# Ordering of the Vector engine's scratch tile in the gated branch accumulation

A Trainium2 kernel in raw Bass, reviewed for correctness before it was run.

## The reference

~~~python
import math
import jax, jax.numpy as jnp
from jax import lax
import numpy as np
D_MODEL = 1024
BATCH = 1
SEQ = 512
DEPTH = 2
RW_HEADS = 8
RW_HEAD_DIM = 64
RW_W = RW_HEADS * RW_HEAD_DIM
DECAY_LORA = 64
ICLR_LORA = 64
GATE_LORA = 128
LNX_EPS = 64e-5
RW_COLS = 3 * RW_W + DECAY_LORA + ICLR_LORA + GATE_LORA
POOL_GROUPS = 4
POOL_W = 512
POOL_GW = POOL_W // POOL_GROUPS
POOL_WINDOWS = (2, 4, 8, 16)
POOL_MAXW = 16
CONV_W = 512
CONV_K = 3
ATT_HQ = 8
ATT_HKV = 2
ATT_G = ATT_HQ // ATT_HKV
ATT_HD = 64
ATT_WINDOW = 128
ATT_BLOCK = 128
ROPE_THETA = 10000.0
ATT_COLS = (ATT_HQ + 2 * ATT_HKV) * ATT_HD
N_BRANCH = 4
GATE_COLS = N_BRANCH * D_MODEL
IN_COLS = RW_COLS + POOL_W + 3 * CONV_W + ATT_COLS + GATE_COLS
IN_SPLITS = (RW_COLS, RW_COLS + POOL_W, RW_COLS + POOL_W + 3 * CONV_W, RW_COLS + POOL_W + 3 * CONV_W + ATT_COLS)
D_FF = ((8 * D_MODEL // 3 + 255) // 256) * 256
NORM_EPS = 1e-6
kernel_name = 'hybrid_gated_parallel_block'
def rms_norm(x, g):
    xf = x.astype(jnp.float32)
    y = xf * lax.rsqrt(jnp.mean(xf * xf, axis=-1, keepdims=True) + NORM_EPS)
    return (y * g.astype(jnp.float32)).astype(x.dtype)
def token_shift(u):
    return jnp.pad(u, ((0, 0), (1, 0), (0, 0)))[:, :-1]
def wkv7_scan(r, decay, k, v, kk, a):
    b, s, h, n = r.shape
    def step(state, inp):
        r_t, w_t, k_t, v_t, kk_t, a_t = inp
        s_kk = jnp.einsum('bhij,bhj->bhi', state, kk_t)
        state = (state * w_t[:, :, None, :]
                 - s_kk[..., None] * (kk_t * a_t)[:, :, None, :]
                 + v_t[..., None] * k_t[:, :, None, :])
        y_t = jnp.einsum('bhij,bhj->bhi', state, r_t)
        return state, y_t
    xs = tuple(jnp.moveaxis(t, 1, 0) for t in (r, decay, k, v, kk, a))
    state0 = jnp.zeros((b, h, n, n), jnp.float32)
    _, ys = lax.scan(step, state0, xs)
    return jnp.moveaxis(ys, 0, 1)
def rwkv7_mixer(p, mu, w_decay_up, w0, a_up, a0, g_up, k_k, k_a, r_k, lnx_g, lnx_b):
    dt = p.dtype
    b, s, _ = p.shape
    p = p.astype(jnp.float32)
    p = p + (token_shift(p) - p) * mu.astype(jnp.float32)
    r, k, v, wd, ad, gd = jnp.split(
        p, [RW_W, 2 * RW_W, 3 * RW_W, 3 * RW_W + DECAY_LORA, 3 * RW_W + DECAY_LORA + ICLR_LORA], axis=-1)
    w = -jax.nn.softplus(-(w0 + jnp.tanh(wd) @ w_decay_up)) - 0.5
    decay = jnp.exp(-jnp.exp(w))
    a = jax.nn.sigmoid(a0 + ad @ a_up)
    g = jax.nn.sigmoid(gd) @ g_up
    heads = lambda t: t.reshape(b, s, RW_HEADS, RW_HEAD_DIM)
    kk = heads(k * k_k)
    kk = kk / jnp.maximum(jnp.sqrt(jnp.sum(kk * kk, axis=-1, keepdims=True)), 1e-12)
    k = k * (1.0 + (a - 1.0) * k_a)
    rh, kh, vh, ah = heads(r), heads(k), heads(v), heads(a)
    y = wkv7_scan(rh, heads(decay), kh, vh, kk, ah)
    mean = jnp.mean(y, axis=-1, keepdims=True)
    var = jnp.mean(jnp.square(y - mean), axis=-1, keepdims=True)
    y = ((y - mean) * lax.rsqrt(var + LNX_EPS)).reshape(b, s, RW_W) * lnx_g + lnx_b
    bonus = jnp.sum(rh * kh * r_k.astype(jnp.float32), axis=-1, keepdims=True) * vh
    y = y + bonus.reshape(b, s, RW_W)
    return (y * g).astype(dt)
def pool_mixer(u, pool_w, pool_scale):
    dt = u.dtype
    b, s, _ = u.shape
    uf = u.astype(jnp.float32)
    cs = jnp.cumsum(uf, axis=1)
    cs_pad = jnp.pad(cs, ((0, 0), (POOL_MAXW, 0), (0, 0)))
    t = jnp.arange(s)
    outs = []
    for gi, win in enumerate(POOL_WINDOWS):
        sl = slice(gi * POOL_GW, (gi + 1) * POOL_GW)
        lag = cs_pad[:, POOL_MAXW - win:POOL_MAXW - win + s, sl]
        count = jnp.minimum(t + 1, win).astype(jnp.float32)[None, :, None]
        outs.append((cs[..., sl] - lag) / count - uf[..., sl])
    z = jnp.stack(outs, axis=2)
    z = jnp.einsum('bsgc,gcd->bsgd', z, pool_w.astype(jnp.float32)).reshape(b, s, POOL_W)
    return (z * pool_scale.astype(jnp.float32)).astype(dt)
def causal_depthwise_conv(u, w):
    c = u.shape[-1]
    return lax.conv_general_dilated(
        u, w[:, None, :].astype(u.dtype), window_strides=(1,), padding=[(CONV_K - 1, 0)],
        dimension_numbers=('NWC', 'WIO', 'NWC'), feature_group_count=c)
def short_conv_mixer(p, conv_w):
    b_gate, c_gate, u = jnp.split(p, [CONV_W, 2 * CONV_W], axis=-1)
    return b_gate * causal_depthwise_conv(c_gate * u, conv_w)
def rope(x, positions):
    half = x.shape[-1] // 2
    inv = ROPE_THETA ** (-jnp.arange(half, dtype=jnp.float32) * 2.0 / x.shape[-1])
    ang = positions.astype(jnp.float32)[..., None] * inv
    cos, sin = jnp.cos(ang)[:, :, None, :], jnp.sin(ang)[:, :, None, :]
    x1, x2 = x[..., :half], x[..., half:]
    return jnp.concatenate([x1 * cos - x2 * sin, x2 * cos + x1 * sin], axis=-1)
def swa_sink_attention(p, positions, q_norm_g, k_norm_g, sinks):
    dt = p.dtype
    b, s, _ = p.shape
    q, k, v = jnp.split(p, [ATT_HQ * ATT_HD, (ATT_HQ + ATT_HKV) * ATT_HD], axis=-1)
    q = rope(rms_norm(q.reshape(b, s, ATT_HQ, ATT_HD), q_norm_g).astype(jnp.float32), positions)
    k = rope(rms_norm(k.reshape(b, s, ATT_HKV, ATT_HD), k_norm_g).astype(jnp.float32), positions)
    v = v.reshape(b, s, ATT_HKV, ATT_HD).astype(jnp.float32)
    nb = s // ATT_BLOCK
    qb = q.reshape(b, nb, ATT_BLOCK, ATT_HKV, ATT_G, ATT_HD)
    def with_prev(t):
        t = t.reshape(b, nb, ATT_BLOCK, ATT_HKV, ATT_HD)
        prev = jnp.pad(t, ((0, 0), (1, 0), (0, 0), (0, 0), (0, 0)))[:, :-1]
        return jnp.concatenate([prev, t], axis=2)
    kc, vc = with_prev(k), with_prev(v)
    scores = jnp.einsum('bnqkgd,bnjkd->bnkgqj', qb, kc) * (ATT_HD ** -0.5)
    qi = jnp.arange(ATT_BLOCK)[:, None] + ATT_BLOCK
    kj = jnp.arange(2 * ATT_BLOCK)[None, :]
    dist = qi - kj
    band = (dist >= 0) & (dist < ATT_WINDOW)
    has_prev = (jnp.arange(nb)[:, None, None] > 0) | (kj >= ATT_BLOCK)[None]
    mask = band[None] & has_prev
    scores = jnp.where(mask[None, :, None, None], scores, -jnp.inf)
    sink = sinks.astype(jnp.float32).reshape(ATT_HKV, ATT_G)[None, None, :, :, None, None]
    m = jnp.maximum(jnp.max(scores, axis=-1, keepdims=True), sink)
    e = jnp.exp(scores - m)
    probs = e / (jnp.sum(e, axis=-1, keepdims=True) + jnp.exp(sink - m))
    o = jnp.einsum('bnkgqj,bnjkd->bnqkgd', probs, vc).reshape(b, s, ATT_HQ * ATT_HD)
    return o.astype(dt)
def setup_inputs(seed: int = 0) -> dict:
    key = jax.random.key(seed)
    ks = jax.random.split(key, 32)
    f32 = jnp.float32
    nrm = lambda i, shape, scale: jax.random.normal(ks[i], shape, f32) * scale
    L = DEPTH
    x = jax.random.normal(ks[0], (BATCH, SEQ, D_MODEL), f32)
    offset = jax.random.randint(ks[1], (BATCH, 1), 0, 1024, dtype=jnp.int32)
    positions = offset + jnp.arange(SEQ, dtype=jnp.int32)[None, :]
    return {
        'x': x,
        'positions': positions,
        'norm1_g': 1.0 + nrm(2, (L, D_MODEL), 0.02),
        'w_in': nrm(3, (L, D_MODEL, IN_COLS), D_MODEL ** -0.5),
        'shift_mu': jax.random.uniform(ks[4], (L, RW_COLS), f32),
        'w_decay_up': nrm(5, (L, DECAY_LORA, RW_W), 0.1 * DECAY_LORA ** -0.5),
        'w0': jax.random.uniform(ks[6], (L, RW_W), f32, -5.0, -0.5),
        'a_up': nrm(7, (L, ICLR_LORA, RW_W), ICLR_LORA ** -0.5),
        'a0': nrm(8, (L, RW_W), 0.1),
        'g_up': nrm(9, (L, GATE_LORA, RW_W), GATE_LORA ** -0.5),
        'k_k': 0.85 + nrm(10, (L, RW_W), 0.05),
        'k_a': 1.0 + nrm(11, (L, RW_W), 0.05),
        'r_k': nrm(12, (L, RW_HEADS, RW_HEAD_DIM), 0.1),
        'lnx_g': 1.0 + nrm(13, (L, RW_W), 0.02),
        'lnx_b': nrm(14, (L, RW_W), 0.02),
        'w_rwkv_out': nrm(15, (L, RW_W, D_MODEL), RW_W ** -0.5),
        'pool_w': nrm(16, (L, POOL_GROUPS, POOL_GW, POOL_GW), POOL_GW ** -0.5),
        'pool_scale': 1.0 + nrm(17, (L, POOL_W), 0.1),
        'w_pool_out': nrm(18, (L, POOL_W, D_MODEL), POOL_W ** -0.5),
        'conv_w': nrm(19, (L, CONV_K, CONV_W), CONV_K ** -0.5),
        'w_conv_out': nrm(20, (L, CONV_W, D_MODEL), CONV_W ** -0.5),
        'q_norm_g': 1.0 + nrm(21, (L, ATT_HD), 0.02),
        'k_norm_g': 1.0 + nrm(22, (L, ATT_HD), 0.02),
        'sinks': nrm(23, (L, ATT_HQ), 1.0),
        'w_attn_out': nrm(24, (L, ATT_HQ * ATT_HD, D_MODEL), (ATT_HQ * ATT_HD) ** -0.5),
        'w_o': nrm(25, (L, D_MODEL, D_MODEL), D_MODEL ** -0.5),
        'norm2_g': 1.0 + nrm(26, (L, D_MODEL), 0.02),
        'w_ffn_gate': nrm(27, (L, D_MODEL, D_FF), D_MODEL ** -0.5),
        'w_ffn_up': nrm(28, (L, D_MODEL, D_FF), D_MODEL ** -0.5),
        'w_ffn_down': nrm(29, (L, D_FF, D_MODEL), D_FF ** -0.5),
    }
def reference(x, positions, norm1_g, w_in, shift_mu, w_decay_up, w0, a_up, a0, g_up, k_k, k_a, r_k,
              lnx_g, lnx_b, w_rwkv_out, pool_w, pool_scale, w_pool_out, conv_w, w_conv_out,
              q_norm_g, k_norm_g, sinks, w_attn_out, w_o, norm2_g, w_ffn_gate, w_ffn_up, w_ffn_down):
    b, s, d = x.shape
    for i in range(DEPTH):
        h = rms_norm(x, norm1_g[i])
        p = h @ w_in[i]
        p_rw, p_pool, p_conv, p_att, p_gate = jnp.split(p, IN_SPLITS, axis=-1)
        y_a = rwkv7_mixer(p_rw, shift_mu[i], w_decay_up[i], w0[i], a_up[i], a0[i], g_up[i],
                          k_k[i], k_a[i], r_k[i], lnx_g[i], lnx_b[i]) @ w_rwkv_out[i]
        y_b = pool_mixer(p_pool, pool_w[i], pool_scale[i]) @ w_pool_out[i]
        y_c = short_conv_mixer(p_conv, conv_w[i]) @ w_conv_out[i]
        y_d = swa_sink_attention(p_att, positions, q_norm_g[i], k_norm_g[i], sinks[i]) @ w_attn_out[i]
        gates = jax.nn.sigmoid(p_gate.astype(jnp.float32)).reshape(b, s, N_BRANCH, d).astype(x.dtype)
        mixed = (gates[:, :, 0] * y_a + gates[:, :, 1] * y_b
                 + gates[:, :, 2] * y_c + gates[:, :, 3] * y_d)
        x = x + mixed @ w_o[i]
        h = rms_norm(x, norm2_g[i])
        x = x + (jax.nn.silu(h @ w_ffn_gate[i]) * (h @ w_ffn_up[i])) @ w_ffn_down[i]
    return x
_drawn_inputs = setup_inputs
def setup_inputs(seed=0):
    import zlib
    import numpy as np
    out = dict(_drawn_inputs(seed))
    spreads = {}
    factors = {'w_decay_up': 8.0,
     'a0': 4.375,
     'k_k': 4.438,
     'k_a': 2.799,
     'lnx_g': 7.569,
     'lnx_b': 7.903,
     'q_norm_g': 8.0,
     'k_norm_g': 8.0,
     'sinks': 64.0,
     'norm2_g': 3.194}
    for name, (base, spread) in spreads.items():
        noise = np.random.default_rng([zlib.crc32(name.encode()), seed]).standard_normal(out[name].shape)
        drawn = base * np.exp(spread * noise) if base else spread * noise
        out[name] = __import__('jax').numpy.asarray(drawn.astype(out[name].dtype))
    for name, factor in factors.items():
        out[name] = (out[name] * factor).astype(out[name].dtype)
    return out
~~~

## The kernel before

This version failed with a data race:

~~~text
RaceCondition: Single-core race (core 0)
WRITE(workA_66) without proper synchronization with prior op READ(workA_66) which is DVE instruction #300, but this WRITE is only synchronized with DVE instructions through #299.
Prior Instruction I-3545 : DVE TensorTensor wait:S[acc_free]>=54 out=[dt.float32@mixed_60_set:[[4096, 128], [1, 512]]] in=[dt.float32@mixed_60_set:[[4096, 128], [1, 512]], dt.float32@workA_66_set+9728:[[12288, 128], [1, 512]]] op=AluOpType.add  update:S[mixed_ready]++1
Current Instruction I-3551 : DVE TensorTensor out=[dt.float32@workA_66_set+9728:[[12288, 128], [1, 512]]] in=[dt.float32@workA_66_set+9216:[[12288, 128], [1, 512]], dt.float32@acc3_set:[[512, 128], [1, 512]]] op=AluOpType.mult  update:S[acc_free]+=2
~~~

Parts that the change does not touch are left out, as marked.

~~~python
from contextlib import ExitStack
import math
import concourse.bass as bass
from concourse import mybir
F32 = mybir.dt.float32
F32R = mybir.dt.float32r
I32 = mybir.dt.int32
U8 = mybir.dt.uint8
ACT = mybir.ActivationFunctionType
ALU = mybir.AluOpType
AX = mybir.AxisListType.X
LAYERS = 2
SEQ = 512
D_MODEL = 1024
KT = D_MODEL // 128
RW_W = 512
IN_COLS = 8704
IN_TILES = IN_COLS // 128
CONV_T0 = (1792 + 512) // 128
POOL_T0 = 1792 // 128
ATT_T0 = (1792 + 512 + 1536) // 128
GATE_T0 = ATT_T0 + 768 // 128
CONV_K = 3
POOL_WINDOWS = (2, 4, 8, 16)
HEADS = 8
WINDOW = 128
CHUNK = 64
D_FF = 2816
FT = D_FF // 128
NORM_EPS = 1e-6
LNX_EPS = 64e-5
ROPE_THETA = 10000.0
MASKED = -1e30
TT = SEQ // 128
CB = 4
RING = 4
BRANCH_ORDER = (2, 1, 3, 0)
PROJ_TILES = GATE_T0
C_PROJ = PROJ_TILES * KT // CB
C_GROUP = (KT + 4) // CB
C_BRANCH = KT * C_GROUP
C_BEFORE_RWKV = C_PROJ + 3 * C_BRANCH
C_WO = C_BEFORE_RWKV + C_BRANCH
C_FFN = C_WO + KT * KT // CB
C_DOWN = C_FFN + 2 * FT * KT // CB
CHUNKS = C_DOWN + KT * FT // CB
BLOCKS = CHUNKS * CB
assert all(c % RING == 0 for c in (C_PROJ, C_BRANCH, C_BEFORE_RWKV, C_WO, C_FFN, C_DOWN, CHUNKS))
ACCS = 4
T_RW = 14
T_CONV = T_RW
T_POOL = T_CONV + 12
T_ATT = T_POOL + 4
T_MIX = PROJ_TILES
T_MIX_A = T_MIX + 2 * KT * 3
T_WO = T_MIX_A + 2 * KT
T_FFN = T_WO + KT
T_DOWN = T_FFN + 2 * FT
_c = 0
COL = {}
# ... lines 61 to 65 left out
PARAM_COLS = _c
_c = 0
CON = {}
# ... lines 69 to 72 left out
CONST_COLS = _c
_c = 0
MSK = {}
# ... lines 76 to 78 left out
MASK_COLS = _c
def hybrid_gated_parallel_block(nc, x_dram, pos_dram, w_dram, params_dram, consts_dram, masks_dram, out_dram):
    DECAY = math.exp(-0.5)
    scratch = nc.dram_tensor("scratch", (7, TT, 128, 4, 128), F32, kind="Internal").ap()
    SA, SR, SB, SK, SV, SG, SBON = range(7)
    with ExitStack() as ctx:
        at = [(nc.sbuf_base + 63) // 64 * 64]
        def place(name, shape, dt, offset=None):
            size = mybir.dt.size(dt)
            for n in shape[1:]:
                size *= n
            if offset is None:
                offset = at[0]
                at[0] += (size + 63) // 64 * 64
            assert offset + size <= nc.sbuf_usable_end, (name, offset + size)
            return nc.alloc_sbuf_tensor_at(name, list(shape), dt, offset=offset)
        xT = place("xT", [128, KT, SEQ], F32)
        consts = place("consts", [128, CONST_COLS], F32)
        masks = place("masks", [128, MASK_COLS], U8)
        params = place("params", [128, PARAM_COLS], F32)
        cosT = place("cosT", [128, SEQ], F32)
        sinT = place("sinT", [128, SEQ], F32)
        raw = place("raw", [128, RING, CB * 128], F32)
        w_hi = place("w_hi", [128, RING, CB * 128], F32R)
        w_lo = place("w_lo", [128, RING, CB * 128], F32R)
        h_hi = place("h_hi", [128, KT, SEQ], F32R)
        h_lo = place("h_lo", [128, KT, SEQ], F32R)
        mixed = place("mixed", [128, KT, SEQ], F32)
        state = place("state", [128, 2, 4, 64], F32)
        wc = place("wc", [128, 4, 8], F32)
        wcl = place("wcl", [128, 4, 2], F32)
        stat = place("stat", [128, 64], F32)
        one_minus_ka = place("one_minus_ka", [128, 4], F32)
        U = at[0]
        KB = 1024
        workA = place("workA", [128, 24, 512], F32, U)
        y3_hi = place("y3_hi", [128, 3, 4, SEQ], F32R, U + 48 * KB)
        y3_lo = place("y3_lo", [128, 3, 4, SEQ], F32R, U + 72 * KB)
        ya_hi = place("ya_hi", [128, 4, SEQ], F32R, U)
        ya_lo = place("ya_lo", [128, 4, SEQ], F32R, U + 8 * KB)
        workR = place("workR", [128, 40, 512], F32, U + 16 * KB)
        mx_hi = place("mx_hi", [128, KT, SEQ], F32R, U + 16 * KB)
        mx_lo = place("mx_lo", [128, KT, SEQ], F32R, U + 32 * KB)
        tmpN = place("tmpN", [128, 5, 512], F32, U + 48 * KB)
        hid_hi = place("hid_hi", [128, FT, SEQ], F32R, U)
        hid_lo = place("hid_lo", [128, FT, SEQ], F32R, U + 44 * KB)
        tmpF = place("tmpF", [128, 4, 512], F32, U + 88 * KB)
        acc = [ctx.enter_context(nc.psum_tensor(f"acc{i}", [128, 512], F32)) for i in range(ACCS)]
        aux = [ctx.enter_context(nc.psum_tensor(f"aux{i}", [128, 512], F32)) for i in range(4)]
        def con(name, w=None):
            c = CON[name]
            return consts[:, c:c + (w or 128)]
        def msk(name, i=0, w=128):
            c = MSK[name] + i * w
            return masks[:, c:c + w]
        def par(name, i=0):
            c = COL[name] + i
            return params[:, c:c + 1]
        def mat(name, i=0):
            c = COL[name] + 128 * i
            return params[:, c:c + 128]
        def W(i, n=512, off=0):
            return workA[:, :, :].rearrange("p s n -> p (s n)")[:, i * 512 + off:i * 512 + off + n]
        def R(i, n=512):
            return workR[:, :, :].rearrange("p s n -> p (s n)")[:, i * 512:i * 512 + n]
        def sems(names):
            made = {n: ctx.enter_context(nc.semaphore(n)) for n in names.split()}
            nums = [s.num for s in made.values()]
            assert max(nums) - min(nums) == len(nums) - 1
            return made, range(min(nums), max(nums) + 1)
        setup, _ = sems("const_loaded x_loaded pos_loaded out_stored setup_step angle_ready")
        L, layer_sems = sems(
            "param_loaded raw0 raw1 raw2 raw3 split_hi split_ready chunk_done acc_free "
            "sq1 ssq1 var1 root1 hf1 hh1 h1 sq2 ssq2 var2 root2 hf2 hh2 h2 "
            "vstep astep praw_ready lora_in_ready lora_done sig_done g_done L_ready Lprev_ready E_done "
            "kksq_ready kkssq_done kk_clamped kk_root rk_ready rk_done staged "
            "st_A st_R st_B st_K st_V st_G st_bonus "
            "cs_ready y_full y_hi_ready y_ready pool_raw pool_mm qraw_ready qsq_ready qssq_done qvar_ready "
            "qroot_ready qn_ready rot_done qk_ready v_turned v_ready vpad_ready "
            "scores_done scores_read negmax_ready exp_done probs_ready turned pt_a pt_v pv_done yd_hi_ready yd_ready "
            "gate_sig mixed_ready mx_hi_ready mx_ready sig_ffn hid_full hid_hi_ready hid_ready")
        S, scan_sems = sems(
            "in_AR in_B in_K in_V in_GB zeroed turned4 tokA_ready tokB_ready tokK_ready tokV_ready "
            "gramB gramB_ready gramT base_ready gramK gramK_ready tkv_done tkv_ready "
            "lx lx_ready lm lm_ready ma_done nma_ready blk_ready blk2_ready reff_mm reff_ready pt_mm pt_ready q_mm q_ready wcl_ready "
            "s_mm s_ready y_mm y_read mean_mm yc_ready var_mm yvar yroot yout_ready ya_hi_ready rstep")
        class Step:
            def __init__(self, eng, sem):
                self.eng, self.sem, self.n = eng, sem, 0
            def __call__(self, ins, by=1):
                ins.then_inc(self.sem, by)
                self.n += by
                self.eng.wait_ge(self.sem, self.n)
        def last_chunk(tile):
            if tile < PROJ_TILES:
                return 2 * tile + 2
            if tile < T_WO:
                g, second = divmod(tile - T_MIX, 2)
                return C_PROJ + C_GROUP * g + 2 + second
            if tile < T_FFN:
                return C_WO + 2 * (tile - T_WO) + 2
            if tile < T_DOWN:
                return C_FFN + 2 * (tile - T_FFN) + 2
            return C_DOWN + -(-(tile - T_DOWN + 1) * FT // CB)
        with nc.Block() as block:
            @block.sync
            def _(sp):
                sp.dma_start(consts[:, :], consts_dram).then_inc(setup["const_loaded"], 16)
                sp.dma_start(masks[:, :], masks_dram).then_inc(setup["const_loaded"], 16)
                sp.dma_start(xT[:, :, :], x_dram).then_inc(setup["x_loaded"], 16)
                sp.dma_start(W(0).bitcast(I32), pos_dram.rearrange("a s -> (a s)").partition_broadcast(128))\
                    .then_inc(setup["pos_loaded"], 16)
                sp.wait_ge(setup["x_loaded"], 16)
            @block.vector
            def _(dve):
                step = Step(dve, setup["setup_step"])
                dve.wait_ge(setup["const_loaded"], 32)
                dve.wait_ge(setup["pos_loaded"], 16)
                step(dve.tensor_copy(W(1), W(0).bitcast(I32)))
                step(dve.tensor_scalar(W(2), W(1), consts[:, CON["inv_freq"]:CON["inv_freq"] + 1], None, ALU.mult))
                c1 = 6.28125
                c2 = float(int((2 * math.pi - c1) * 2 ** 21)) / 2 ** 21
                c3 = 2 * math.pi - c1 - c2
                big = 1.5 * 2.0 ** 23
                for i, shift in ((3, 0.0), (4, 0.25)):
                    step(dve.tensor_scalar(W(5), W(2), 1 / (2 * math.pi), shift, ALU.mult, ALU.add))
                    step(dve.tensor_scalar(W(5), W(5), big, None, ALU.add))
                    step(dve.tensor_scalar(W(5), W(5), -big, None, ALU.add))
                    step(dve.scalar_tensor_tensor(W(i), W(5), -c1, W(2), ALU.mult, ALU.add))
                    step(dve.scalar_tensor_tensor(W(i), W(5), -c2, W(i), ALU.mult, ALU.add))
                    step(dve.scalar_tensor_tensor(W(i), W(5), -c3, W(i), ALU.mult, ALU.add))
                    step(dve.tensor_scalar(W(i), W(i), shift * 2 * math.pi, math.pi, ALU.add, ALU.min))
                    dve.tensor_scalar(W(i), W(i), -math.pi, None, ALU.max).then_inc(setup["angle_ready"], 1)
            @block.scalar
            def _(act):
                act.wait_ge(setup["angle_ready"], 2)
                act.activation(sinT[:, :], W(3), ACT.Sin)
                act.activation(cosT[:, :], W(4), ACT.Sin)
        def norm_act(act, i, sq, rstd, hf):
            for k in range(KT):
                if k >= 2:
                    act.wait_ge(L[f"ssq{i}"], k - 1)
                act.activation(sq[k % 2], xT[:, k, :], ACT.Square).then_inc(L[f"sq{i}"], 1)
            act.wait_ge(L[f"var{i}"], 1)
            act.activation(rstd, rstd, ACT.Sqrt).then_inc(L[f"root{i}"], 1)
            for k in range(KT):
                act.wait_ge(L[f"hf{i}"], k + 1)
                act.activation(h_hi[:, k, :], hf[k % 2], ACT.Copy).then_inc(L[f"hh{i}"], 1)
        def norm_pe(pe, i, sq):
            for k in range(KT):
                pe.wait_ge(L[f"sq{i}"], k + 1)
                pe.matmul(aux[0][:, :], con("ones"), sq[k % 2], start=(k == 0), stop=(k == KT - 1))\
                    .then_inc(L[f"ssq{i}"], 1)
        def norm_dve(dve, step, i, gain, rstd, hf):
            dve.wait_ge(L[f"ssq{i}"], KT)
            dve.tensor_scalar(rstd, aux[0][:, :], 1.0 / D_MODEL, NORM_EPS, ALU.mult, ALU.add).then_inc(L[f"var{i}"], 1)
            dve.wait_ge(L[f"root{i}"], 1)
            step(dve.reciprocal(rstd, rstd))
            def low(k):
                dve.wait_ge(L[f"hh{i}"], k + 1)
                dve.tensor_tensor(h_lo[:, k, :], hf[k % 2], h_hi[:, k, :].bitcast(F32), ALU.subtract)\
                    .then_inc(L[f"h{i}"], 1)
            for k in range(KT):
                if k >= 2:
                    dve.wait_ge(L[f"h{i}"], k - 1)
                dve.scalar_tensor_tensor(hf[k % 2], xT[:, k, :], par(gain, k), rstd, ALU.mult, ALU.mult)\
                    .then_inc(L[f"hf{i}"], 1)
                dve.wait_ge(L[f"hf{i}"], k + 1)
                if k >= 1:
                    low(k - 1)
            low(KT - 1)
        def blocks_pe(pe, bank, first, rhs, chunk0, slot0=0, ready=None):
            for k, (hi, lo) in enumerate(rhs):
                c, b = divmod(first + k, CB)
                slot = (slot0 + c) % RING
                if b == 0 or k == 0:
                    pe.wait_ge(L["split_ready"], chunk0 + (c + 1))
                if ready:
                    pe.wait_ge(ready, k + 1)
                wh, wl = (w[:, slot, b * 128:b * 128 + 128] for w in (w_hi, w_lo))
                pe.matmul(bank[:, :], wh, hi, start=(k == 0), stop=False)
                pe.matmul(bank[:, :], wh, lo, start=False, stop=False)
                mm = pe.matmul(bank[:, :], wl, hi, start=False, stop=(k == len(rhs) - 1))
                if b == CB - 1:
                    mm.then_inc(L["chunk_done"], 1)
        h_rhs = [(h_hi[:, k, :], h_lo[:, k, :]) for k in range(KT)]
        def group_pe(pe, tile, bank0, chunk0, slot0, rhs, free):
            if free:
                pe.wait_ge(L["acc_free"], tile - ACCS + 1)
            blocks_pe(pe, acc[bank0], 0, h_rhs, chunk0, slot0)
            if free:
                pe.wait_ge(L["acc_free"], tile - ACCS + 2)
            blocks_pe(pe, acc[bank0 + 1], KT, rhs, chunk0, slot0)
        def group_act(act, n, tile, bank0, done, sg):
            act.wait_ge(L["chunk_done"], done)
            act.wait_ge(L["acc_free"], tile - 2)
            act.activation(sg, acc[bank0][:, :], ACT.Sigmoid).then_inc(L["gate_sig"], 1)
        def group_dve(dve, n, tile, bank0, done, sg, tmp, out, first):
            dve.wait_ge(L["chunk_done"], done)
            dve.wait_ge(L["gate_sig"], n)
            dve.tensor_tensor(out if first else tmp, sg, acc[bank0 + 1][:, :], ALU.mult).then_inc(L["acc_free"], 2)
            if not first:
                dve.wait_ge(L["acc_free"], tile + 2)
                dve.tensor_tensor(out, out, tmp, ALU.add).then_inc(L["mixed_ready"], 1)
        def branch_loop(eng, n0, tile0, chunk0, what, rhs=None, sg=None, tmp=None):
            with eng.Fori(0, 2) as it:
                for g in range(4):
                    tile = it * 8 + (tile0 + 2 * g)
                    chunk = it * (4 * C_GROUP) + (chunk0 + C_GROUP * g)
                    slot0 = (C_GROUP * g) % RING
                    bank0 = 2 * g % ACCS
                    n = it * 4 + (n0 + g + 1)
                    if what == "pe":
                        group_pe(eng, tile, bank0, chunk, slot0, rhs, True)
                    if what == "act":
                        if g >= 0:
                            group_act(eng, n, tile, bank0, chunk + 2, sg[g % 2])
                    if what == "dve":
                        out = mixed[:, bass.ds(it * 4 + g, 1), :].rearrange("p a n -> p (a n)")
                        group_dve(eng, n, tile, bank0, chunk + 3, sg[g % 2], tmp, out, False)
        def load_chunks(sp, layer, c0, c1):
            stream = w_dram.rearrange("l c p n -> (l c) p n")
            def load(c, s, rel):
                if rel is not None:
                    sp.wait_ge(L["split_ready"], rel)
                sp.dma_start(raw[:, s, :], stream[bass.ds(layer * CHUNKS + c, 1)].rearrange("a p n -> (a p) n"))\
                    .then_inc(L[f"raw{s}"], 16)
            if c0 == 0:
                for s in range(RING):
                    load(s, s, None)
                c0 = RING
            with sp.Fori(c0 // RING, c1 // RING) as r:
                for s in range(RING):
                    load(r * RING + s, s, r * RING + (s - RING + 1))
        def split_chunks(pool, c0, c1):
            def split(s, loaded, free, done):
                pool.wait_ge(L[f"raw{s}"], loaded)
                if free is not None:
                    pool.wait_ge(L["chunk_done"], free)
                pool.tensor_tensor(w_hi[:, s, :], raw[:, s, :], con("ones", 1).broadcast_to([128, CB * 128]), ALU.mult).then_inc(L["split_hi"], 1)
                pool.wait_ge(L["split_hi"], done)
                pool.tensor_tensor(w_lo[:, s, :], raw[:, s, :], w_hi[:, s, :].bitcast(F32), ALU.subtract)\
                    .then_inc(L["split_ready"], 1)
            if c0 == 0:
                for s in range(RING):
                    split(s, 16, None, s + 1)
                c0 = RING
            with pool.Fori(c0 // RING, c1 // RING) as r:
                for s in range(RING):
                    split(s, r * 16 + 16, r * RING + (s - RING + 1), r * RING + (s + 1))
        with nc.Fori(0, LAYERS) as layer:
            with nc.Block() as block:
                SQ, RSTD, HF = [W(0), W(1)], W(2), [W(3), W(4)]
                LW, SGD = W(5), W(6)
                r_, k_, v_, d_ = W(7), W(8), W(9), W(10)
                sig_, L_, Lp_ = W(11), W(12), W(13)
                E1, E2, E3 = W(14), W(15), W(16)
                a_, kk_, g_ = W(17), W(18), W(19)
                kksq_, kkn_ = W(0), W(1)
                stA, stB, stK, bonus_, rk_ = W(2), W(3), W(4), W(12), W(13)
                praw = [W(20, 513, 513 * i) for i in range(3)]
                Cs, cu, ct = W(20), W(21, 514), W(23, 500, 12)
                ct = W(23)
                yf = [W(10), W(11)]
                pbuf, q1, q2, zp = W(0, 528), W(5, 528), W(13, 528), [W(15), W(16)]
                qraw = [W(17), W(18), W(6)]
                qsq, qrst = W(19), W(12)
                Qf = [W(2), W(3), W(4), W(7)]
                kA, kB = W(20, 640), W(22, 640)
                vtok = W(8, 640).rearrange("p (s n) -> p s n", s=5)
                probs = [W(0, 1024), W(13, 1024)]
                pT = W(15, 1024)
                sgA, tmpA = [W(17), W(18)], W(19)
                row_order = [12, 13] + [i for j in range(4) for i in (j, 4 + j, 8 + j)]
                @block.sync
                def _(sp):
                    sp.dma_start(params[:, :], params_dram[bass.ds(layer, 1)].rearrange("a p n -> (a p) n"))\
                        .then_inc(L["param_loaded"], 16)
                    load_chunks(sp, layer, 0, C_BEFORE_RWKV + 2 * RING)
                @block.gpsimd
                def _(pool):
                    split_chunks(pool, 0, C_BEFORE_RWKV + RING)
                @block.tensor
                def _(pe):
                    norm_pe(pe, 1, SQ)
                    def proj(tile, ready=None):
                        if tile >= ACCS:
                            pe.wait_ge(L["acc_free"], tile - ACCS + 1)
                        blocks_pe(pe, acc[tile % ACCS], 0, h_rhs, 2 * tile, 2 * tile, ready)
                    def lora(j):
                        if j == 0:
                            pe.wait_ge(L["lora_in_ready"], 2)
                            pe.wait_ge(L["acc_free"], 2)
                            pe.wait_ge(L["var1"], 1)
                        else:
                            pe.wait_ge(L["staged"], 5 * j)
                            pe.wait_ge(L["sig_done"], 2 * j)
                            pe.wait_ge(L["g_done"], j)
                        up = mat("lora_up", j)
                        pe.matmul(aux[0][:, :], up[0:64], LW[0:64], start=True, stop=True).then_inc(L["lora_done"], 1)
                        pe.matmul(aux[1][:, :], up[64:128], LW[64:128], start=True, stop=True)\
                            .then_inc(L["lora_done"], 1)
                        pe.matmul(aux[2][:, :], mat("g_up", j), SGD, start=True, stop=True).then_inc(L["lora_done"], 1)
                    def kk_norm(j):
                        pe.wait_ge(L["kksq_ready"], j + 1)
                        if j >= 1:
                            pe.wait_ge(L["kk_clamped"], j)
                        pe.matmul(aux[3][:, :], con("same_head"), kksq_, start=True, stop=True)\
                            .then_inc(L["kkssq_done"], 1)
                    def rk_sum(j):
                        pe.wait_ge(L["rk_ready"], j + 1)
                        pe.matmul(aux[0][:, :], con("same_head"), rk_, start=True, stop=True).then_inc(L["rk_done"], 1)
                    proj(0, L["h1"])
                    proj(1)
                    for j in range(5):
                        t0 = 2 + 3 * j
                        proj(t0)
                        if j >= 1:
                            kk_norm(j - 1)
                        proj(t0 + 1)
                        proj(t0 + 2)
                        if j >= 1:
                            rk_sum(j - 1)
                        if j < 4:
                            lora(j)
                    for t in range(T_CONV + 3, T_POOL):
                        proj(t)
                    def pool_mm(g):
                        pe.wait_ge(L["acc_free"], T_POOL + g + 1)
                        if g == 0:
                            pe.wait_ge(L["staged"], 20)
                        if g >= 2:
                            pe.wait_ge(L["y_full"], 4 + g - 1)
                        pe.matmul(aux[g % 2][:, :], mat("pool_w", g), zp[g % 2], start=True, stop=True)\
                            .then_inc(L["pool_mm"], 1)
                    def q_ssq(i):
                        pe.wait_ge(L["qsq_ready"], i + 1)
                        pe.matmul(aux[2][:, :], con("same_head"), qsq, start=True, stop=True).then_inc(L["qssq_done"], 1)
                    def q_rot(i):
                        pe.wait_ge(L["qn_ready"], i + 1)
                        if i >= 1:
                            pe.wait_ge(L["qk_ready"], i)
                        pe.matmul(aux[3][:, :], con("rot"), qraw[i % 3], start=True, stop=True).then_inc(L["rot_done"], 1)
                    for g in range(4):
                        proj(T_POOL + g)
                        if g >= 1:
                            pool_mm(g - 1)
                    for i in range(6):
                        proj(T_ATT + i)
                        if i == 0:
                            pool_mm(3)
                        if i >= 1:
                            q_ssq(i - 1)
                        if i >= 2:
                            q_rot(i - 2)
                    q_rot(4)
                    pe.wait_ge(L["qraw_ready"], 6)
                    for b in range(TT):
                        mm = pe.transpose(aux[0][:, b * 128:b * 128 + 128], qraw[5 % 3][:, b * 128:b * 128 + 128],
                                          con("eye"))
                    mm.then_inc(L["v_turned"], 1)
                    def group(n):
                        group_pe(pe, T_MIX + 2 * n, 2 * n % ACCS, C_PROJ + C_GROUP * n, C_GROUP * n % RING,
                                 [(y3_hi[:, n // 8, k, :], y3_lo[:, n // 8, k, :]) for k in range(4)], True)
                    pe.wait_ge(L["v_ready"], 1)
                    pe.wait_ge(L["vpad_ready"], 3)
                    pe.wait_ge(L["qk_ready"], 5)
                    pe.wait_ge(L["y_ready"], 8)
                    for n in range(8):
                        b, jj = divmod(n, 2)
                        if n >= 1:
                            pe.wait_ge(L["yd_ready"], n)
                        for tj in range(2):
                            for pr in range(2):
                                rows = slice(64 * pr, 64 * pr + 64)
                                keys = kA if pr == jj else kB
                                mm = pe.matmul(aux[pr][:, tj * 256:tj * 256 + 256],
                                               Qf[2 * jj + tj][rows, b * 128:b * 128 + 128],
                                               keys[rows, b * 128:b * 128 + 256], start=True, stop=True)
                        mm.then_inc(L["scores_done"], 1)
                        group(2 * n)
                        pe.wait_ge(L["probs_ready"], n + 1)
                        if n >= 1:
                            pe.wait_ge(L["pt_a"], n)
                            pe.wait_ge(L["pt_v"], n)
                        for pr in range(2):
                            for s in range(4):
                                mm = pe.transpose(aux[2 + pr][:, s * 128:s * 128 + 128],
                                                  probs[n % 2][:, pr * 512 + s * 128:pr * 512 + s * 128 + 128],
                                                  con("eye"))
                        mm.then_inc(L["turned"], 1)
                        group(2 * n + 1)
                        pe.wait_ge(L["pt_a"], n + 1)
                        pe.wait_ge(L["pt_v"], n + 1)
                        for pr in range(2):
                            for tj in range(2):
                                for blk in range(2):
                                    src = pr * 512 + tj * 256 + blk * 128
                                    mm = pe.matmul(aux[0][64 * pr:64 * pr + 64, tj * 128:tj * 128 + 128],
                                                   vtok[:, b + blk, 64 * jj:64 * jj + 64], pT[:, src:src + 128],
                                                   start=(blk == 0), stop=(blk == 1))
# ... lines 480 to 586 left out
                def _(dve):
# ... lines 588 to 734 left out
                    for n in range(8):
                        b, jj = divmod(n, 2)
                        P = probs[n % 2]
# ... lines 738 to 775 left out
            with nc.Fori(0, TT) as tt:
                with nc.Block() as block:
                    GB = R(0, 2048).rearrange("p (g j w t) -> p g j w t", g=2, j=4, w=2)
                    GK = R(4, 2048).rearrange("p (g j w t) -> p g j w t", g=2, j=4, w=2)
# ... lines 780 to 785 left out
                    AR = R(27, 1024).rearrange("p (j w t) -> p j w t", j=4, w=2)
# ... lines 787 to 793 left out
                    LEVELS = 5
# ... lines 795 to 1035 left out
            with nc.Block() as block:
                SQ, RSTD, HF = [tmpN[:, 0, :], tmpN[:, 1, :]], tmpN[:, 2, :], [tmpN[:, 3, :], tmpN[:, 4, :]]
# ... lines 1038 to 1045 left out
                def _(pe):
# ... lines 1047 to 1059 left out
                    for m in range(KT):
                        pe.wait_ge(L["acc_free"], T_DOWN + m - ACCS + 1)
                        first = m * FT
                        blocks_pe(pe, acc[m % ACCS], first, [(hid_hi[:, k, :], hid_lo[:, k, :]) for k in range(FT)],
                                  C_DOWN, 0)
                @block.scalar
                def _(act):
                    branch_loop(act, 24, T_MIX_A, C_BEFORE_RWKV, "act", sg=sgC)
                    for m in range(KT):
                        if m % 4 == 0:
                            act.wait_ge(L["mixed_ready"], 16 + KT)
                        act.activation(mx_hi[:, m, :], mixed[:, m, :], ACT.Copy).then_inc(L["mx_hi_ready"], 1)
                    act.wait_ge(L["acc_free"], T_FFN)
# ... lines 1073 to 1123 left out
def tile_blocks(w, rows, cols):
    L = w.shape[0]
# ... lines 1126 to 1148 left out
def small_params(inp):
    import numpy as np
    L = inp["x"].shape[0] and inp["w_in"].shape[0]
# ... lines 1152 to 1163 left out
def constants():
# ... lines 1165 to 1184 left out
    u = np.concatenate([same & (row < col), same & (row <= col), pair, pair.T, *levels, scan], axis=1).astype(np.uint8)
    assert f.shape[1] == CONST_COLS and u.shape[1] == MASK_COLS
    return np.ascontiguousarray(f), np.ascontiguousarray(u)
def kernel(**inputs):
# ... lines 1189 to 1203 left out
    args = [nc.dram_tensor(n, a.shape, _mybir.dt.from_np(a.dtype), kind="ExternalInput").ap() for n, a in arrays.items()]
    out = nc.dram_tensor("out_dram", (128, KT, SEQ), _mybir.dt.float32, kind="ExternalOutput").ap()
# ... lines 1206 to 1210 left out
~~~

## The change

The change orders successive gated groups on the Vector engine. Each group multiplies a branch projection by its sigmoid gate into one shared scratch tile, then adds that tile into `mixed`. Before a group overwrites the scratch, the Vector engine now waits until `mixed_ready` shows that the previous group's add has completed. The first branch, which writes `mixed` directly, and the first accumulating group need no such wait.

~~~diff
--- before.py
+++ after.py
@@ -275,8 +275,10 @@
             act.activation(sg, acc[bank0][:, :], ACT.Sigmoid).then_inc(L["gate_sig"], 1)
         def group_dve(dve, n, tile, bank0, done, sg, tmp, out, first):
             dve.wait_ge(L["chunk_done"], done)
             dve.wait_ge(L["gate_sig"], n)
+            if not first and not (isinstance(n, int) and n == KT + 1):
+                dve.wait_ge(L["mixed_ready"], n - (KT + 1))
             dve.tensor_tensor(out if first else tmp, sg, acc[bank0 + 1][:, :], ALU.mult).then_inc(L["acc_free"], 2)
             if not first:
                 dve.wait_ge(L["acc_free"], tile + 2)
                 dve.tensor_tensor(out, out, tmp, ALU.add).then_inc(L["mixed_ready"], 1)
~~~

## The check

The check is the build for the chip, then a run in the instruction-level simulator with its race detector on. The run must end, and the outputs must be finite and agree with the reference within bounds. The ways it can end:

A. it passes
B. a data race: two accesses to the same memory (SBUF, PSUM or DRAM) that nothing orders, a PSUM bank conflict among them
C. a semaphore race: a wait that different increments can meet, or an increment or clear that is not ordered with a wait and can change what the wait sees
D. deadlock or hang: instructions wait on each other for ever, whether the build finds the cycle, the simulator stops, or the run times out
E. NaN or inf turns up in an output or on the way
F. wrong values: finite, but they differ from the reference by more than the check allows
G. a read of memory that was never written or still holds another tile's data, or an access out of bounds
H. the build refuses the kernel: no space, an operand or instruction that the hardware rules do not allow, or a check of the builder such as low-precision accumulation
I. the chip stops the program with an error

## The review, before the run

**The reported race.** The prior add waits for `acc_free>=54`, which is `tile + 2`, so `tile` is 52. `T_MIX` is 36, so this is group index 8, or n = 9 counted from one. The racing write takes `W(18)` times `acc3` into `W(19)`, which is index 9, n = 10. `tmpA` is a single tile, and nothing made multiply n = 10 wait for add n = 9. The wait `dve.wait_ge(L["acc_free"], tile + 2)` covers a group's own multiply, not its add. This matches "only synchronized through #299".

**Count of the new wait.** `mixed_ready` rises once per group with `first` false. Tile 52 as the first add shows that groups 1 to 8 are `first`. Before group n, n - 9 adds have been issued, and the wait asks for `n - (KT + 1)` = n - 9. That is every earlier add, exactly.
- n = 10 waits for 1, which only add 9 can supply.
- n = 17, the first trip of what should be branch 3's loop (call not shown), waits for 8.
- n = 25, from `branch_loop(..., 24, ...)`, waits for 16.
- n = 32 waits for 23; its own add then makes 24.

ACT's `wait_ge(L["mixed_ready"], 16 + KT)` also expects 24, so the increments agree.

**Is n counted from one on DVE?** `wait_ge(L["gate_sig"], n)` needs the one-based count, or DVE would read `sg` before ACT wrote it. `branch_loop` forms `it * 4 + (n0 + g + 1)`. The attention call is not shown, but nine groups ran without a race on `sg`.

**Deadlock.** The awaited increments come from adds already issued on the same in-order queue. Each such add waits only for its own multiply. PE and ACT add nothing to that cycle.

**Symbolic n.** Inside `Fori`, `isinstance(n, int)` is false and the wait is emitted with an expression. Subtracting a constant is already used in `tile - ACCS + 1` and `tile - 2`. One more register expression per group is a small build risk.

**Gate buffers.** ACT rewrites `sg[g % 2]` after `acc_free >= tile - 2`, the count once group idx - 2 has multiplied. Safe.

**Accumulator banks.** PE reuses a pair four tiles later and waits for `tile - ACCS + 1`, then `+ 2`. The +2 comes from the DVE multiply, which already waited for `gate_sig`, so ACT's read of the gate bank is finished too.

**`mixed`.** Group 9 reads what group 1's multiply wrote, ordered by `acc_free`. Group 17 rewrites group 9's tile after `mixed_ready >= 8`. ACT reads after 24.

**Weight ring.** Chunk c reloads `raw` after `split_ready >= c - 3`. Its split waits for `chunk_done >= c - 3`. `C_PROJ` = 72 and `C_BEFORE_RWKV` = 144 are multiples of four, so the slots agree. Safe.

**Norm helpers.** `sq` and `hf` are double-buffered, with waits of k - 1 from k = 2. Safe.

**Memory overlays.** `workA` ends at U + 48 KB, where `y3_hi` begins. `workR` overlays `y3`, but in a later block. The tile choices of the last block are partly unseen.

**Numerics.** The arithmetic is unchanged. Weights and activations keep hi/lo pairs and three matmuls.

**Least trust.** The failing run stopped in the first layer, in the fifth of eight attention trips. Branch 3's loop, the RWKV scan, the output projection, the FFN and the second layer come after that point, and much of their code is not shown. Another unordered scratch reuse there would be a new race. The attention trips repeat a pattern that already ran clean for four trips. `branch_loop` uses the same corrected helper.

Chances: A 0.62, B 0.20, C 0.03, D 0.04, E 0.01, F 0.05, G 0.02, H 0.02, I 0.01.

Forecast: A

## The result

The version passed the check.

## Why

**What the failed run fixes.** The earlier version stopped at two Vector instructions on `workA_66_set+9728`. A `W` tile is 512 elements and 19 × 512 = 9728, so this is `W(19)`, the scratch named in `sgA, tmpA = [W(17), W(18)], W(19)`. The read waited for `acc_free>=54`, which is `tile + 2`, so `tile` is 52. `T_MIX` is 36 and a group takes two tiles, so the reader is the add of group n = 9. The writer multiplies `W(18)` by `acc3`, which is the next group, n = 10.

**Why nothing ordered the two.** The add's only wait, `dve.wait_ge(L["acc_free"], tile + 2)`, covers its own group's multiply. The next multiply waited for `chunk_done` and `gate_sig`, which PE and ACT raise. Neither says that the earlier add is done. Both accesses sit on one engine, and the detector still required a semaphore.

**What orders them now.** The add raises `mixed_ready`, and the next multiply stands behind `dve.wait_ge(L["mixed_ready"], n - (KT + 1))`. Groups 1 to 8 write `mixed` directly and do not raise `mixed_ready`, so n - 9 adds precede group n. The wait asks for all of them: 1 at n = 10, 8 at n = 17, 16 at n = 25, 23 at n = 32. The total after n = 32 is 24, which agrees with ACT's `act.wait_ge(L["mixed_ready"], 16 + KT)`. Only this wait differs between the failing and the passing version, so the pair of runs decides that the missing edge was the fault.

**Slips that would have broken it (none was run).**
- With `n - KT`, group 10 would wait for two adds. In code order on the same queue come add 9, this wait, multiply 10 and add 10. The wait would need add 10, which stands behind it, and the Vector engine would hang.
- With `n - (KT + 2)`, group 10 would wait for zero, and the same race would remain.
- With the wait after the multiply instead of before it, the write would still be unordered.
- With n counted from zero, the group at tile 54 would have n = 9 and fall into the exemption `n == KT + 1`, so the racing multiply would keep no wait.

**No cycle.** Every awaited add stands earlier in the Vector queue. Each such add waits only for its own multiply, which stands earlier still.

**`mixed`.** Add 17 reads and rewrites the tile that add 9 wrote. The wait before multiply 17 asks for eight adds, and add 17 follows it in program order, so this pair is ordered too. The earlier version stopped before that.

**Gate tiles and banks.** ACT rewrites `sg[g % 2]` after `act.wait_ge(L["acc_free"], tile - 2)`. At tile 52 that is 50, the count after seven groups, and the seventh was the last to read that gate tile. PE refills a bank pair behind `tile - ACCS + 1` and `tile - ACCS + 2`; the multiply raises `acc_free` by 2 after `gate_sig`, so ACT has already read the gate bank.

**Not settled.** The passing run shows that the scan, the output projection, the FFN and the second layer hold as well, but much of their code is left out, so what orders them is not traced here. Whether the exemption at n = 9 is needed, or a wait for zero would also do, was not run.

## On a chip

The Trainium skill, page "VectorE: DVE Perf Modes", reports stale data on trn2 when one Vector instruction reads what the previous one wrote with no semaphore between; it gives no measurement for the opposite order, a write after a read, so whether the old race would have shown on a chip stays open. The Trainium skill, page "ScalarE: Activation LUTs", gives table approximations with error budgets for `Sqrt` and `Sigmoid`, so the margin of the result on a chip needs its own measurement. Nothing shown is a run on a chip.

## The review in hindsight

The review forecast A, and that was right. The deciding step was to turn the tool's numbers into a group: `acc_free>=54` to tile 52 to n = 9, then to check that `n - (KT + 1)` equals the number of adds already issued. It also checked the ends of the count against ACT's `16 + KT` and closed the deadlock question by queue order.

One supporting argument is weaker than it reads. "The attention trips repeat a pattern that already ran clean for four trips" holds for the scores, softmax and transposes. It does not hold for the accumulation: the first four trips issue groups 1 to 8, which take the `first` path and touch neither the scratch nor `mixed_ready`. The other four trips take the path with the add, which had failed at its second group. The ordering of the scratch did not need this argument, because the count of the wait carried it.

Keeping a fifth of the chance for a further race was fair, since the earlier run had stopped before most of the kernel.

## What to carry to other kernels

When a single scratch tile is written and read by the same engine in every trip, look for a wait that makes the next write follow the last read; a wait that covers only the trip's own write is not that edge. Check such a wait by counting the increments issued before it in queue order: one too many waits on a later instruction of the same queue, and one too few leaves the race. Where some trips raise no increment, as with a first branch that writes directly, take them out of the count and check both its first and its last value.
